# A change to a kernel

A Trainium2 kernel in Tile. Each change is traced through the code before it is run; then its result is given, and at the end why.

## The inputs

From the reference program:

~~~python
D_MODEL = 1024
BATCH = 1
SEQ = 2048
DEPTH = 1
GLA_HEADS = 4
GLA_DK = 64
GLA_DV = 128
GLA_QK_WIDTH = GLA_HEADS * GLA_DK
GLA_WIDTH = GLA_HEADS * GLA_DV
GATE_RANK = 16
GATE_NORMALIZER = 16.0
CHUNK = 64
CONV_WIDTH = D_MODEL // 2
CONV_GROUPS = 8
CONV_K = 3
MIX_WIDTH = GLA_WIDTH + CONV_WIDTH
D_FF = int(math.ceil(8 * D_MODEL / 3 / 256) * 256)
NORM_EPS = 1e-6
COL_Q = GLA_QK_WIDTH
COL_K = GLA_QK_WIDTH
COL_V = GLA_WIDTH
COL_G = GLA_WIDTH
COL_A = GATE_RANK
COL_CB = CONV_WIDTH
COL_CC = CONV_WIDTH
COL_CH = CONV_WIDTH
IN_COLS = COL_Q + COL_K + COL_V + COL_G + COL_A + COL_CB + COL_CC + COL_CH
kernel_name = "hymba_gla_shortconv_block"
_drawn_inputs = setup_inputs
def setup_inputs(seed: int = 0) -> dict:
    key = jax.random.key(seed)
    ks = jax.random.split(key, 16)
    f32 = jnp.float32
    n = lambda k, shape, scale: (jax.random.normal(k, shape, f32) * scale)
    return {
        "x": n(ks[0], (BATCH, SEQ, D_MODEL), 1.0),
        "norm1_g": 1.0 + n(ks[1], (DEPTH, D_MODEL), 0.02),
        "w_in": n(ks[2], (DEPTH, D_MODEL, IN_COLS), D_MODEL ** -0.5),
        "w_gate_up": n(ks[3], (DEPTH, GATE_RANK, GLA_QK_WIDTH), GATE_RANK ** -0.5),
        "b_gate": n(ks[4], (DEPTH, GLA_QK_WIDTH), 0.01),
        "gla_norm_g": 1.0 + n(ks[5], (DEPTH, GLA_DV), 0.02),
        "conv_w": n(ks[6], (DEPTH, CONV_K, CONV_WIDTH), CONV_K ** -0.5),
        "w_out": n(ks[7], (DEPTH, MIX_WIDTH, D_MODEL), MIX_WIDTH ** -0.5),
        "norm2_g": 1.0 + n(ks[8], (DEPTH, D_MODEL), 0.02),
        "w_ffn_gate": n(ks[9], (DEPTH, D_MODEL, D_FF), D_MODEL ** -0.5),
        "w_ffn_up": n(ks[10], (DEPTH, D_MODEL, D_FF), D_MODEL ** -0.5),
        "w_ffn_down": n(ks[11], (DEPTH, D_FF, D_MODEL), D_FF ** -0.5),
        "norm_f_g": 1.0 + n(ks[12], (D_MODEL,), 0.02),
    }
def setup_inputs(seed=0):
    import zlib
    import numpy as np
    out = dict(_drawn_inputs(seed))
    spreads = {}
    factors = {'b_gate': 8.0, 'gla_norm_g': 6.834, 'norm2_g': 4.98, 'norm_f_g': 2.887}
    for name, (base, spread) in spreads.items():
        noise = np.random.default_rng([zlib.crc32(name.encode()), seed]).standard_normal(out[name].shape)
        drawn = base * np.exp(spread * noise) if base else spread * noise
        out[name] = __import__('jax').numpy.asarray(drawn.astype(out[name].dtype))
    for name, factor in factors.items():
        out[name] = (out[name] * factor).astype(out[name].dtype)
    return out
~~~

## The kernel

This version passes the check below. Parts that the changes do not touch are left out, as marked.

~~~python
from contextlib import ExitStack, contextmanager
from collections import deque
from functools import partial
from itertools import chain
import concourse.bass as bass
import concourse.tile as tile
from concourse import mybir
from concourse._compat import with_exitstack
from concourse.masks import make_identity
F32 = mybir.dt.float32
F32R = mybir.dt.float32r
U32 = mybir.dt.uint32
# ... lines 13 to 17 left out
P = 128
D = 1024
SEQ = 2048
PB = 512
NB = SEQ // PB
KD = D // P
PT = PB // P
HEADS = 4
# ... lines 26 to 28 left out
LAST_GROUP = GROUPS[-1]
# ... lines 30 to 37 left out
C_G1, C_G2, C_GF, C_BG, C_GN, C_CW = 0, 8, 16, 24, 26, 27
N_SMALL = 39
@with_exitstack
def tile_hymba_block(ctx, tc, x, xt, win, wa, wgu, wout, wffn, wdown, wdown_first, small, out):
    nc = tc.nc
    act, dve, pool, pe = nc.scalar, nc.vector, nc.gpsimd, nc.tensor
    def pool_of(name, bufs, **kw):
        return ctx.enter_context(tc.tile_pool(name=name, bufs=bufs, **kw))
# ... lines 46 to 54 left out
    mixer = mixing.enter_context(tc.tile_pool(name="mixer", bufs=1))
    mtiny = mixing.enter_context(tc.tile_pool(name="mtiny", bufs=2))
    bx = [mixing.enter_context(tc.tile_pool(name="bx", bufs=11)), None]
    ident = const.tile([P, P], F32, name="ident")
# ... lines 59 to 77 left out
    carry = mixer.tile([P, HEADS, P], F32, name="carry")
# ... lines 79 to 87 left out
    s_kq, s_d, s_v, s_g = scratch("sk", 4), scratch("sd", 2), scratch("sv", 4), scratch("sg", 4)
# ... lines 89 to 99 left out
        for half in range(2)
    ]
    s_h2 = {n: [dram.tile([P, PB], F32, name=f"sf{n}_{k}") for k in range(4)] for n in LATER}
    s_h2p = {
        n: [made_ahead(f"sh{n}_{k}", n) for k in range(4)] for _, n in PRODUCTS
    }
    s_h1 = {
        n: [made_ahead(f"si{n}_{k}", n) for k in range(4)] for _, n in PRODUCTS
    }
    def col(c):
        return sml[:, c : c + 1]
    def bank(name="mm"):
        return ps.tile([P, PB], F32, name=name, tag="mm")
    def tt(name):
        return tp.tile([P, PB], F32, name=name, tag="t")
    def bt(name, shape=(P, PB)):
        return bx[0].tile(list(shape), F32, name=name, tag="b")
    def load(dst, src):
        return nc.sync.dma_start(dst, src)
    def store(dst, src):
        return nc.sync.dma_start(dst, src)
    last_hi, last_lo, raw_loads = [], [], []
    last_out = []
    unit_splits, unsplit = [], []
    @contextmanager
    def behind(marks):
        with ExitStack() as stack:
            for m in marks:
                stack.enter_context(tc.issue_after(m.ins))
            yield
    tails, late, ordered = {}, [], []
    def queued(eng, issue):
        with behind([tails[eng]] if eng in tails else []):
            tails[eng] = issue()
        return tails[eng]
    def catch_up():
        while late:
            last_lo[:] = [queued(dve, late.pop(0))]
    def split_in_order(src, hi, lo, gain=None):
        scale = 1.0 if gain is None else gain
        last_hi[:] = [queued(act, lambda: act.activation(hi, src, AF.Copy, scale=scale))]
        catch_up()
        top = hi.bitcast(F32)
        if gain is None:
            late.append(lambda: dve.tensor_tensor(lo, src, top, ALU.subtract))
        else:
            late.append(
                lambda: dve.scalar_tensor_tensor(lo, src, gain, top, ALU.mult, ALU.subtract)
# ... lines 148 to 159 left out
    def newton(y, v, l, y0):
        dve.tensor_tensor(l, y0, y0, ALU.mult)
        dve.scalar_tensor_tensor(l, l, -0.5, v, ALU.mult, ALU.mult)
        dve.scalar_tensor_tensor(y, l, 1.5, y0, ALU.add, ALU.mult)
    def column_rstd(ssq, n, rb=None):
        rb = ssq if rb is None else rb
        tot = bank("tot")
# ... lines 167 to 169 left out
    def position_rstd(n, *sums, into=()):
        s, rb = bank("rs"), bank("rb_ps")
        tot, v, l = [s[:, i * PT : (i + 1) * PT] for i in range(3)]
        y = tiny.tile([P, PT], F32, name="py", tag="py")[:]
        for t in range(PT):
            for i, ssq in enumerate(sums):
# ... lines 176 to 179 left out
        dve.tensor_scalar(v, tot, 1.0 / n, EPS, ALU.mult, ALU.add)
        rsqrt_by_exponent(v, l, y)
        rep = bt("rep", (P, PT, P))
        last_rep[:] = [
            dve.tensor_copy(rep[:], y.rearrange("p (t c) -> p t c", c=1).to_broadcast([P, PT, P]))
        ]
        for dst in (rb, *into):
            for t in range(PT):
                pe.transpose(dst[:, t * P : (t + 1) * P], rep[:, t, :], ident[:])
        return rb
    def rsqrt_by_exponent(v, l, y):
        li = l.bitcast(I32)
        dve.tensor_scalar(li, v.bitcast(I32), 1, None, ALU.arith_shift_right)
        dve.tensor_scalar(y.bitcast(I32), li, -1, 0x5F3759DF, ALU.mult, ALU.add)
        for _ in range(3):
            dve.tensor_tensor(l, v, y, ALU.mult)
            dve.scalar_tensor_tensor(l, l, -0.5, y, ALU.mult, ALU.mult)
            dve.scalar_tensor_tensor(y, l, 1.5, y, ALU.add, ALU.mult)
    last_rep = []
    def finish_rstd(v, tot, n, rb=None):
        l, y0 = bt("l"), bt("y0")
        act.activation(l[:], tot[:], AF.Ln, bias=eps[:], scale=1.0 / n)
        act.activation(y0[:], l[:], AF.Exp, scale=-0.5)
        dve.tensor_scalar(v[:], tot[:], 1.0 / n, EPS, ALU.mult, ALU.add)
        newton((v if rb is None else rb)[:], v[:], l[:], y0[:])
    background = []
    pace, ahead, hurry = [0], [], []
    def step():
        while background:
            try:
                next(background[0])
                return
            except StopIteration:
                background.pop(0)
    def tick():
        pace[0] += 1
        if pace[0] % 2 == 0 or hurry:
            step()
        elif ahead and pace[0] % 4 == 1:
            next(ahead[0], None)
    def in_turn(one, *others):
        for other in others:
            for _ in other:
                yield
                if next(one, True) is None:
                    yield
        yield from one
    def unhurried():
        hurry.clear()
        yield
    def pause(n):
        for _ in range(n):
            yield
    def drain_background(until=lambda: False):
        while background and not until():
            step()
    def split_op(src):
        o = opp.tile([P, 2, PB], F32R, name="op", tag="op")
        split(src, o[:, 0, :], o[:, 1, :])
        return o
    def no_operands():
        return {b: [] for _, b in PRODUCTS}
    def combine(src, g, rb, put):
        order = [kj for k in range(4) for kj in ((k, 0), (k, 1), (k + 4, 1), (k + 4, 0))]
        ahead = deque()
        def fetch():
            if order:
                k, j = order.pop(0)
                h = bt("h")
                load(h[:], src(k, j))
                ahead.append((k, j, h))
        def quad():
            k, j, h = ahead.popleft()
            fetch()
            return scaled(col(g + k), rb[j], h)
        fetch()
        fetch()
        for k in range(4):
            b11 = quad()
            put("B11", k, b11)
            yield
            b12, t1 = quad(), bt("t1")
            pool.tensor_tensor(t1[:], b12[:], b11[:], ALU.subtract)
            put("T1", k, t1)
            yield
            b22 = quad()
            pool.tensor_tensor(t1[:], b22[:], t1[:], ALU.subtract)
            put("T2", k, t1)
            yield
            pool.tensor_tensor(b12[:], b22[:], b12[:], ALU.subtract)
            put("T3", k, b12)
            yield
            b21 = quad()
            put("B21", k, b21)
            yield
            pool.tensor_tensor(t1[:], b21[:], t1[:], ALU.subtract)
            put("T4", k, t1)
            yield
            put("B22", k, b22)
            yield
    halves = []
    def weight_quarter(src):
# ... lines 282 to 284 left out
        else:
            h = wqp.tile([P, 2, PB], F32R, name="wq", tag="wq")
            if n == PB // 2:
                halves.append(h[:, :, n:])
            h = h[:, :, 0:n]
        split(src, h[:, 0, :], h[:, 1, :])
        catch_up()
        return h
    def raw_weights(src):
        n = src.shape[-1]
        raw = rawp.tile([P, 4 * PB], F32, name="raw", tag="raw")[:, 0 : 4 * n]
        raw = raw.rearrange("p (a n) -> p a n", a=4)
        raw_loads.append(load(raw, src))
        return raw
    def unit_weights(src, raw=None, between=()):
        raw = raw_weights(src) if raw is None else raw
        between = iter(between)
        def others():
            for job in next(between, ()):
                job()
        n = src.shape[-1]
        a11, a12, a22, a21 = [raw[:, i, :] for i in range(4)]
        s1 = rawp.tile([P, PB], F32, name="s1", tag="s1", bufs=1)[:, 0:n]
        w = {"A11": weight_quarter(a11)}
        pool.tensor_tensor(s1, a21, a22, ALU.add)
# ... lines 310 to 312 left out
        others()
        w["S2"] = weight_quarter(a11)
        others()
        w["A12"] = weight_quarter(a12)
        others()
        w["S3"] = weight_quarter(a21)
        others()
        pool.tensor_tensor(a12, a12, a11, ALU.subtract)
        w["S4"] = weight_quarter(a12)
        others()
        w["A22"] = weight_quarter(a22)
        others()
# ... lines 325 to 334 left out
    def unit(src, ops, into=None, onto=None, raw=None, between=()):
        w = unit_weights(src, raw, between)
        if ordered:
            catch_up()
            ordered.clear()
        unit_splits[:] = last_hi + last_lo
        with behind(unit_splits):
            for y, o in unsplit:
                split(y[:], o[:, 0, :], o[:, 1, :])
        unsplit.clear()
        def mul(i, o=None):
            first = o is None
            o = bank() if first else o
            n, m = PRODUCTS[i]
            for k in range(len(ops[m])):
                product_step(o, w[n], ops[m], k, first)
            tick()
            return o
        def plus(t, o):
            dve.tensor_tensor(t[:], o[:], t[:], ALU.add)
            return t
        def copied(name, o, at):
            if onto is not None:
                return plus(onto[at], o)
            t = tt(name) if into is None else into[at]
            last_out[:] = [act.activation(t[:], o[:], AF.Copy)]
            return t
        oa = mul(0)
        c11 = copied("c11", oa, (0, 0))
        ob = mul(1)
        c22 = copied("c22", ob, (1, 1))
        mul(2, oa)
        c12 = copied("c12", oa, (0, 1))
        plus(c11, mul(3))
        mul(4, oa)
        plus(c22, oa)
        mul(5, ob)
        plus(c12, ob)
        mul(6, oa)
        if into is not None or onto is not None:
            copied("c21", oa, (1, 0))
        return [(0, 0, c11, False), (1, 1, c22, False), (0, 1, c12, False), (1, 0, oa, True)]
    def settled(c, in_psum):
        if not in_psum:
            return c
        s = tt("c11")
        act.activation(s[:], c[:], AF.Copy)
        return s
    last_silu = []
    def silu(c, in_psum):
        s = tt("sg") if in_psum else c
        last_silu[:] = [act.activation(s[:], c[:], AF.Silu)]
        return s
    def row_stats(b):
        ssq = mtiny.tile([P, PT, 2], F32, name="ssq", tag="ssq")
        def fetch(t):
            xs = [bt("xn") for _ in range(2)]
            for e, xn in enumerate(xs):
                r0 = b * PB + t * P
                load(xn[:], x[r0 : r0 + P, e * PB : (e + 1) * PB])
            return xs
        nxt = fetch(0)
        yield
        for t in range(PT):
            xs = nxt
            if t + 1 < PT:
                nxt = fetch(t + 1)
            with behind(last_out or unit_splits):
                for e, xn in enumerate(xs):
                    act.activation(xn[:], xn[:], AF.Square, accum_out=ssq[:, t, e : e + 1])
# ... lines 405 to 419 stand in the diff
        h, raw_op, rows, w = {}, {}, {}, {}
        for j in range(2):
            for k in range(KD):
                if j:
                    h[k, j] = bt("h")
                elif k < 4:
                    h[k, j] = tiny.tile(
                        [P, PB], F32, name="h", tag=("ssx0", "ssx1", "rb", "rb")[k],
# ... lines 428 to 431 left out
        def fetch_x(k, j):
            load(h[k, j][:], xt[j, :, k, :])
        def fetch_w(i):
            load(w_raw[:, i, :], win[0][:, i, :])
        def fetch_rows(b, t):
            rows[b, t] = opp.tile([P, 2 * PB], F32, name="xr", tag="op")
            r0 = b * PB + t * P
            load(rows[b, t][:], x[r0 : r0 + P, :])
# ... lines 440 to 471 stand in the diff
            split(src, w[n][:, 0, :], w[n][:, 1, :])
        def operand(k, j):
            x = raw_op[k, j] = opp.tile([P, 2, PB], F32R, name="op", tag="op")
            split_in_order(h[k, j][:], x[:, 0, :], x[:, 1, :], col(C_G1 + k))
        def square(b, t):
            if b not in squares:
                squares[b] = mtiny.tile([P, PT, 2], F32, name="ssq", tag="ssq")
            r = rows[b, t][:]
            queued(
                act,
                lambda: act.activation(
                    r, r, AF.Square, accum_out=squares[b][:, t, 0:1]
                ),
            )
        def first_estimate(b):
            v, l, y = [mtiny.tile([P, PT], F32, name=n, tag=n) for n in ("msq", "rl", "ry")]
            ssq = squares[b][:, :, 0]
            queued(
                dve, lambda: dve.tensor_scalar(v[:], ssq, 1.0 / D, EPS, ALU.mult, ALU.add)
            )
            queued(act, lambda: act.activation(l[:], v[:], AF.Ln))
            queued(act, lambda: act.activation(y[:], l[:], AF.Exp, scale=-0.5))
            return v, l, y
        def spread(v, l, y):
            for f in (
                lambda: dve.tensor_tensor(l[:], y[:], y[:], ALU.mult),
                lambda: dve.scalar_tensor_tensor(l[:], l[:], -0.5, v[:], ALU.mult, ALU.mult),
                lambda: dve.scalar_tensor_tensor(v[:], l[:], 1.5, y[:], ALU.add, ALU.mult),
            ):
                queued(dve, f)
            rep = bt("rep", (P, PT, P))
            for t in range(PT):
                queued(
                    dve,
                    lambda: dve.tensor_copy(
                        rep[:, t, :], v[:, t : t + 1].to_broadcast([P, P])
                    ),
                )
            return rep
        def turn(rep, mark):
            rb = bank("rb_ps")
            with behind([mark]):
                for t in range(PT):
                    done = pe.transpose(rb[:, t * P : (t + 1) * P], rep[:, t, :], ident[:])
            return rb, done
# ... lines 517 to 534 stand in the diff
        def final(n, k, y):
            o = opp.tile([P, 2, PB], F32R, name="op", tag="op")
            ops[n].append(o)
            split(y[:], o[:, 0, :], o[:, 1, :])
        def made(n):
            for k in range(4):
                b11, b12, b21, b22 = h[k, 0], h[k, 1], h[k + 4, 0], h[k + 4, 1]
                y, a, b = {
                    "B11": (b11, None, None), "B21": (b21, None, None), "B22": (b22, None, None),
                    "T1": (b11, b12, b11), "T2": (b11, b22, b11), "T3": (b12, b22, b12),
                    "T4": (b11, b21, b11),
                }[n]
# ... lines 547 to 553 stand in the diff
            pe.matmul(acc[:], q[:, 1, c], x[:, 0, :], start=False, stop=False)
            return pe.matmul(acc[:], q[:, 0, c], x[:, 1, :], start=False, stop=last)
        def column(k, j):
            for r in range(2):
                if k == 0:
                    o[0, r, j] = bank()
# ... lines 560 to 652 stand in the diff
        return y
    def gate_weights():
        raw = bt("wa", (P, KD, 32))
        load(raw[:], wa)
        top = wa_sb[:, 0 : 12 * 32].rearrange("p (k e c) -> p k e c", e=6, c=16)
        low = wa_sb[:, 12 * 32 : 20 * 32].rearrange("p (k e c) -> p k e c", e=4, c=16)
        r0, r1 = raw[:, 0:4, 0:16], raw[:, 4:8, 0:16]
        with behind(unit_splits):
            split(r0, top[:, :, 2, :], top[:, :, 3, :])
            split(r0, top[:, :, 4, :], top[:, :, 5, :])
            split(r1, low[:, :, 2, :], low[:, :, 3, :])
        yield
    def h1_ahead():
        def put(n, k, h):
            if n in WHOLE:
                store(s_h1[n][k][:], h[:])
                return
            hi, lo = [bx[0].tile([P, PB], F32R, name=e, tag="b") for e in ("hi", "lo")]
            split(h[:], hi[:], lo[:])
# ... lines 672 to 679 stand in the diff
        for _, n in PRODUCTS:
            ops[n] = [(load_whole if n in WHOLE else load_pair)(p) for p in src[n]]
        return ops
    def load_whole(src):
        o = opp.tile([P, 2, PB], F32R, name="op", tag="op")
        load(o[:, 1, :].bitcast(F32), src[:])
        split(o[:, 1, :].bitcast(F32), o[:, 0, :], o[:, 1, :])
        return o
    def load_pair(src):
        o = opp.tile([P, 2, PB], F32R, name="op", tag="op")
        load(o[:].bitcast(F32), src[:])
        return o
    def second_factor():
        low = slice(64, 96)
        factor = carry.rearrange("p h c -> p (h c)")
# ... lines 695 to 699 left out
        dve.memset(carry[:], 0.0)
    def gate(half, ops):
        a = bank("a_ps")
        names = "B11", "T1", "B21", "B22"
        for n in names:
            for k in range(4):
                q = {"B11": 3 * k + 1, "T1": 3 * k, "B21": 2 * k + 13, "B22": 2 * k + 12}[n]
                w = wa_sb[:, 32 * q : 32 * q + P]
                for e in range(2):
                    pe.matmul(
                        a[:], w, ops[n][k][:, e, :], start=(n, k, e) == ("B11", 0, 0),
                        stop=n == "B22" and k == 3 and e == 1, skip_group_check=True,
                    )
        stacks = []
        if half == 0:
            second_factor()
        for j in range(2):
            stack = bx[0].tile([96, PB], F32R, name="a_sb", tag="b")
            r, low = [slice(32 * n, 32 * n + 32) for n in (j, 1 - j)]
            act.activation(stack[r, :], a[r, :], AF.Copy)
            act.activation(stack[64:96, :], a[r, :], AF.Copy)
            dve.tensor_tensor(stack[low, :], a[r, :], stack[r, :].bitcast(F32), ALU.subtract)
            stacks.append(stack)
        yield
        for j in range(2):
            small = decays[2 * half + j] = [
                mtiny.tile([P, 2, PT], F32, name=n, tag=n, bufs=4) for n in ("em", "dn", "el")
            ]
            for i in range(2):
                z = bank("z")
                pe.matmul(
                    z[:], wgu_sb[:, i * P : (i + 1) * P], stacks[j][:], start=True, stop=True
                )
                forget_gate(2 * half + j, i, z, *small)
                yield
    def forget_gate(b, i, z, em, dn, el):
        bg = col(C_BG + i)
        t1, t2 = bt("g1"), bt("g2")
        act.activation(t1[:], z[:], AF.Abs, bias=bg)
        dve.tensor_scalar(t2[:], z[:], bg, 0.0, ALU.add, ALU.min)
# ... lines 740 to 742 left out
        for t in range(PT):
            s = slice(t * P, (t + 1) * P)
            dve.tensor_tensor_scan(t1[:, s], ones[:], t2[:, s], 0.0, ALU.mult, ALU.add)
        bs = t1.rearrange("p (a b) -> p a b", b=P)
        dd = t2.rearrange("p (a b) -> p a b", b=P)
        act.activation(em[:, i, :], bs[:, :, 63], AF.Exp, scale=1.0 / 16.0)
        dve.tensor_tensor(dd, bs, bs[:, :, 63:64].to_broadcast([P, PT, P]), ALU.subtract)
        act.activation(el[:, i, :], dd[:, :, P - 1], AF.Exp, scale=1.0 / 16.0)
        dve.tensor_tensor(dn[:, i, :], em[:, i, :], el[:, i, :], ALU.mult)
        store(s_d[b][i][:], t2[:])
# ... lines 753 to 764 stand in the diff
        for i0 in (0, 2):
            for r, j, c, p in next(units):
                store(s_g[2 * half + j][i0 + r][:], silu(c, p)[:])
        background.append(gla_half(half))
        for i0 in (0, 2):
            cc = {(r, j): settled(c, p) for r, j, c, p in next(units)}
            ch = {(r, j): c for r, j, c, _ in next(units)}
            for r in range(2):
                i = i0 + r
                left = halo[:, i, :]
                for j in range(2):
                    s = tp.tile([P, PB + 2], F32, name="u", tag="t")
                    dve.tensor_tensor(s[:, 2:], ch[r, j][:], cc[r, j][:], ALU.mult)
# ... lines 778 to 780 left out
                    act.activation(y[:], s[:, 0:PB], AF.Copy, scale=col(C_CW + i))
                    for n in (1, 2):
                        dve.scalar_tensor_tensor(
                            y[:], s[:, n : n + PB], col(C_CW + 4 * n + i), y[:], ALU.mult, ALU.add
# ... lines 785 to 787 left out
            for r, j, c, _ in next(units):
                y = cc[r, j]
                dve.tensor_tensor(y[:], c[:], y[:], ALU.mult)
                hi = tp.tile([P, PB], F32R, name="hi", tag="t")
                split(y[:], hi[:], y[:].bitcast(F32R))
                dst = s_mix[2 * half + j][i0 + r]
                store(dst[:, 0, :], hi[:].bitcast(F32))
                store(dst[:, 1, :], y[:])
    def gla_half(half):
        chunks = [(b, t) for b in (2 * half, 2 * half + 1) for t in range(PT)]
        with tc.issue_after(last_silu[0].ins):
            tables = act.preload_act_table_set("natural_log_exp_and_others")
        with tc.issue_after(tables.ins):
            nxt = gla_load(*chunks[0])
        o = None
        for n, (b, t) in enumerate(chunks):
            cur = nxt
            s = gla_scores(b, t, *cur)
            yield
            if o is not None:
                gla_finish(*chunks[n - 1], *o)
                yield
            if n + 1 < len(chunks):
                nxt = gla_load(*chunks[n + 1])
            o = gla_outputs(b, t, *s)
            yield
        gla_finish(b, t, *o)
        done.add((b, t))
        yield
    decays = {}
    done = set()
    def gla_load(b, t):
        s = slice(t * P, (t + 1) * P)
        kq, e, vt, g = [bt(n, (P, 4, P)) for n in ("kq", "ee", "vt", "gt")]
        for dst, src in ((kq, s_kq[b]), (e[:, 2:4, :], s_d[b]), (vt, s_v[b]), (g, s_g[b])):
            for i, r in enumerate(src):
                load(dst[:, i, :], r[:, s])
        act.activation(e[:, 0:2, :], e[:, 2:4, :], AF.Exp, scale=-1.0 / 16.0)
        act.activation(e[:, 2:4, :], e[:, 2:4, :], AF.Exp, scale=1.0 / 16.0)
        dve.tensor_tensor(kq[:, 0:2, :], kq[:, 0:2, :], e[:, 0:2, :], ALU.mult)
        dve.scalar_tensor_tensor(
            kq[:, 2:4, :], kq[:, 2:4, :], 0.125, e[:, 2:4, :], ALU.mult, ALU.mult
        )
        return kq, e, vt, g
    def gla_scores(b, t, kq, kt, v, g):
        sc = [ps.tile([P, 2, P], F32, name="sc", tag="mm") for _ in range(2)]
# ... lines 834 to 841 left out
        for i in range(2):
            pe.transpose(kt_ps[:, i, :], kq[:, i, :], ident[:])
        v_ps = ps.tile([P, HEADS, P], F32, name="v_ps", tag="mm")
        for h in range(HEADS):
            pe.transpose(v_ps[:, h, :], v[:, h, :], ident[:])
        act.activation(kt[:, 0:2, :], kt_ps[:], AF.Copy)
        act.activation(v[:], v_ps[:], AF.Copy)
        if b or t:
            em = decays[b][0]
            for h in range(HEADS):
                i, r = h // 2, slice(64 * (h % 2), 64 * (h % 2) + 64)
                act.activation(carry[r, h, :], state[i][r, :], AF.Copy, scale=em[r, i, t : t + 1])
        return kq, kt, v, g
    def gla_outputs(b, t, kq, kt, v, g):
        first = b == 0 and t == 0
        _, dn, el = decays[b]
        o = ps.tile([P, HEADS, P], F32, name="o_ps", tag="mm")
        for h in range(HEADS):
            pe.matmul(o[:, h, :], scores[:, h, :], v[:, h, :], start=True, stop=first)
            if not first:
                pe.matmul(o[:, h, :], kq[:, 2 + h // 2, :], carry[:, h, :], start=False, stop=True)
        if b < NB - 1 or t < PT - 1:
# ... lines 864 to 870 left out
            for i in range(2):
                last = el[:, i, t : t + 1]
                if first:
                    dve.tensor_scalar(state[i][:], kv[:, i, :], last, None, ALU.mult)
                else:
                    kvs = mtiny.tile([P, P], F32, name="kvs", tag="kvs", bufs=1)
                    dve.tensor_scalar(kvs[:], kv[:, i, :], last, None, ALU.mult)
# ... lines 878 to 880 left out
        ssq, l, y0 = [mtiny.tile([P, HEADS], F32, name=n, tag=n) for n in ("hsq", "hl", "hy")]
# ... lines 882 to 898 left out
    def plain_weights(src, n):
        raw = rawp.tile([P, 4, PB], F32, name="raw", tag="raw")
# ... lines 901 to 916 left out
    def out_proj(half, ops, ahead=None, rest=None):
        ssq = []
# ... lines 919 to 955 left out
    def h2_first(ssq, ops):
        for _ in range(6):
            yield
        rb = []
        for j in range(2):
            rb.append(tiny.tile([P, PB], F32, name="rb2", tag="rb"))
# ... lines 962 to 969 left out
    def h2_rest(ops):
        hs = deque()
        order = [(n, k) for n in LATER[:-1] for k in range(4)]
        def fetch():
            if order:
                n, k = order.pop(0)
                h = bt("h")
                load(h[:], s_h2[n][k][:])
                hs.append((n, h))
        for _ in range(4):
# ... lines 980 to 993 left out
        rb = []
# ... lines 995 to 1005 left out
        ops, loads = no_operands(), raw_loads[-2]
        for _, n in PRODUCTS:
# ... lines 1008 to 1042 left out
    def ffn_down(half):
# ... lines 1044 to 1046 left out
        for u, m0 in enumerate(GROUPS):
            ms = range(m0, m0 + (3 if u else 2))
            last = m0 == LAST_GROUP
            if last:
                drain_background()
            raw = None
            if u:
                raw = raw_weights(wdown[4 * u - 4])
# ... lines 1055 to 1063 left out
            for d0 in range(0, KD, 2):
# ... lines 1065 to 1077 left out
                xs = []
                if u < 3:
                    for d in (d0, d0 + 1):
                        xs.append((y[d, u - 1], bt("x1")))
                        load(xs[-1][1][:], s_x1[2 * half + u - 1][d][:])
                if last and half and d0 == KD - 2:
# ... lines 1084 to 1086 left out
                unit(src, ops, onto=onto, raw=None if d0 else raw)
                for r, j in ((0, 0), (1, 1), (0, 1), (1, 0)):
                    yy = onto[r, j]
                    if last and half:
                        sum_squares(ssq[j], yy, j not in begun)
                        begun.add(j)
                    elif last:
                        store(s_x1[2 * half + j][d0 + r][:], yy)
                for yy, x1 in xs:
                    pool.tensor_tensor(yy, x1[:], yy, ALU.add)
        if half == 0:
            ahead[:] = [finish_later(half)]
    def finish_later(half):
        for j in range(2):
            ssq = tiny.tile([P, PB], F32, name="ssx0", tag="ssx0", bufs=1)
            for d in range(KD):
                y = bt("y")
                load(y[:], s_x1[2 * half + j][d][:])
                yield
                sum_squares(ssq, y[:], d == 0)
            yield
            rb = position_rstd(D, ssq)
            for d in range(KD):
                y = bt("y")
                load(y[:], s_x1[2 * half + j][d][:])
                yield
                dve.scalar_tensor_tensor(y[:], y[:], col(C_GF + d), rb[:], ALU.mult, ALU.mult)
                store(out[2 * half + j, :, d, :], y[:])
    def last_unit(src, ops, b12, y, ssq):
        raw = raw_weights(src)
        w = [weight_quarter(raw[:, i, :]) for i in (0, 1, 3, 2)]
        columns = (ops["B11"], ops["B21"]), (b12, ops["B22"])
        def gain(d, j):
            return act.activation(y[d, j], y[d, j], AF.Copy, scale=col(C_GF + d))
        totals = [bank("rs") for _ in range(2)]
        def add_up(j, ssq, first):
            for t in range(PT):
# ... lines 1124 to 1127 left out
        def factors(j):
            v, y0 = [tiny.tile([P, PT], F32, name="py", tag="py") for _ in range(2)]
            l = totals[j][:, PT : 2 * PT]
            dve.tensor_scalar(v[:], totals[j][:, 0:PT], 1.0 / D, EPS, ALU.mult, ALU.add)
            rsqrt(v[:], v[:], l, y0[:])
            rep = bt("rep", (P, PT, P))
            c = v.rearrange("p (t c) -> p t c", c=1)
            last_rep[:] = [dve.tensor_copy(rep[:], c.to_broadcast([P, PT, P]))]
            return rep
        def spread(j, rep):
            rb = bank("rb_ps")
            for t in range(PT):
                turned = pe.transpose(rb[:, t * P : (t + 1) * P], rep[:, t, :], ident[:])
            act.activation(ssq[j][:], rb[:], AF.Copy)
            return rb, turned
        def scale(j, d, rb):
            eng, by = (dve, rb) if rb is not None else (pool, ssq[j])
            eng.tensor_tensor(y[d, j], y[d, j], by[:], ALU.mult)
            store(out[2 + j, :, d, :], y[d, j])
        for d in range(KD - 2):
# ... lines 1148 to 1152 left out
        for j in range(2):
            for r in range(2):
                o = bank()
                for i in range(2):
                    with ExitStack() as stack:
                        if j or r or i:
                            stack.enter_context(tc.issue_after(done.ins))
                        if j and r and i:
                            rb, done = spread(0, rep)
# ... lines 1162 to 1170 left out
                yy = y[KD - 2 + r, j]
                added = dve.tensor_tensor(yy, o[:], yy, ALU.add)
                q[j] = tt("q")
                with tc.issue_after(tables.ins):
                    act.activation(q[j][:], yy, AF.Square)
                gain(KD - 2 + r, j)
                if not r:
                    pool.tensor_tensor(ssq[j][:], ssq[j][:], q[j][:], ALU.add)
                if j and not r:
                    add_up(0, ssq[0], True)
                    add_up(0, q[0], False)
                    rep = factors(0)
        for d in (4, 7):
            with tc.issue_after(added.ins):
                scale(0, d, rb)
        add_up(1, q[1], False)
        rep = factors(1)
        rb1, _ = spread(1, rep)
        for d in range(KD):
            scale(1, d, None if d in (2, 5) else rb1)
    act.preload_act_table_set("natural_log_exp_and_others")
    ops, raw, between = opening()
# ... lines 1193 to 1201 stand in the diff
    drain_background(lambda: len(background) < 2)
    ops = load_pairs(s_h1)
    background.append(gate(1, ops))
    in_proj(1, ops)
    drain_background(lambda: (1, PT - 1) in done)
    ssq = out_proj(0, build_mix(0))
    drain_background(lambda: (3, PT - 1) in done)
    h2 = no_operands()
    ssq = out_proj(1, build_mix(1), h2_first(ssq, h2), h2_rest(h2))
    ahead.append(h2_ahead(ssq))
    mixing.close()
    bx[:] = [
        ctx.enter_context(tc.tile_pool(name=n, bufs=bufs, reuse_waits="tile"))
        for n, bufs in (("fx", 11), ("fo", 3))
    ]
    for half in range(2):
# ... lines 1218 to 1220 left out
    for _ in ahead[0]:
        pass
_INS = ["x", "xt", "win", "wa", "wgu", "wout", "wffn", "wdown", "wdown_first", "small"]
_OUTS = [((NB, P, KD, PB), "float32")]
def _layout(i):
# ... lines 1226 to 1233 left out
    def unit(m, c0, c1):
        t0, t1 = tiles(m, c0), tiles(m, c1)
        quads = [t0[:4], t0[4:], t1[4:], t1[:4]]
        return np.stack(quads).transpose(2, 0, 1, 3).reshape(P, 4, PB)
    win = [unit(w, s, s + P) for s in (k, q, v, v + 256, g, g + 256)]
    for i0 in (0, 256):
        win += [unit(w, s + i0, s + i0 + P) for s in (cc, ch, cb)]
    wa = np.zeros((P, KD, 32), w.dtype)
    wa[:, :, :16] = w[:, a : a + 16].reshape(KD, P, 16).transpose(1, 0, 2)
    wgu = np.zeros((4, 32, 256), w.dtype)
    wgu[:, :16] = np.asarray(i["w_gate_up"])[0]
    wg, wu = np.asarray(i["w_ffn_gate"])[0], np.asarray(i["w_ffn_up"])[0]
    ff = []
    for m in range(NF // 2):
        ff += [unit(s, 2 * m * P, (2 * m + 1) * P) for s in (wg, wu)]
    def stream(m, n, group):
        t = np.stack([tiles(m, d * P) for d in range(KD)])
        t = t.reshape(KD // group, group, -1, P, P).transpose(0, 2, 1, 3, 4).reshape(n, 16, P, P)
        return t.transpose(0, 2, 1, 3).reshape(n, P, 4, PB)
    wd = np.asarray(i["w_ffn_down"])[0]
    def down(m0, n):
        us = []
        for d0 in range(0, KD, 2):
            t0, t1 = [tiles(wd, (d0 + e) * P)[2 * m0 : 2 * (m0 + n)] for e in range(2)]
            us.append(np.stack([t0[0::2], t0[1::2], t1[1::2], t1[0::2]]))
# ... lines 1259 to 1269 left out
    return {
        "x": c(x),
        "xt": c(x.reshape(NB, PB, KD, P).transpose(0, 3, 2, 1)),
        "win": c(np.stack(win)),
        "wa": wa,
        "wgu": wgu.reshape(P, 256),
# ... lines 1276 to 1281 left out
def kernel(**inputs):
# ... lines 1283 to 1285 left out
    from concourse import mybir as _mybir
    from concourse.bass_utils import run_bass_kernel_spmd as _run
# ... lines 1288 to 1290 left out
    for name in _INS:
        a = given[name]
        arrays[f"in_{name}_dram"] = a
        args.append(
            nc.dram_tensor(
# ... lines 1296 to 1298 left out
    for i, (shape, dtype) in enumerate(_OUTS):
        dt = _mybir.dt.from_np(_np.dtype(dtype))
        args.append(nc.dram_tensor(f"out_{i}_dram", shape, dt, kind="ExternalOutput").ap())
# ... lines 1302 to 1306 left out
~~~

## The check

Each version is built for the chip and then run in the instruction-level simulator with its race detector on. The run must end, and the outputs must be finite and agree with the reference within bounds. A version can fail by a data race, a semaphore race, a deadlock, NaN or inf, wrong values, a read of memory that it has not written, or a refusal by the build. The simulator fills memory that was never written with NaN and refuses most reads of bytes that still belong to an earlier tile. Tile gives a tile its slot at its first write; tiles of one tag take their slots in the order in which the code first writes them, while other ready work may be reordered; a deadlock over slots is found when the kernel is built.

## Change 1, to the kernel above

~~~diff
--- before.py
+++ after.py
@@ -405,15 +405,18 @@
             yield
         dve.tensor_tensor(ssq[:, :, 0], ssq[:, :, 0], ssq[:, :, 1], ALU.add)
         squares[b] = ssq
-    def rows_rstd(ssq):
+    def rows_rstd(ssq, rb):
         v, l, y = [mtiny.tile([P, PT], F32, name=n, tag=n) for n in ("msq", "rl", "ry")]
         dve.tensor_scalar(v[:], ssq, 1.0 / D, EPS, ALU.mult, ALU.add)
         rsqrt_by_exponent(v[:], l[:], y[:])
-        rb_ps, rep = bank("rb_ps"), bt("rep", (P, PT, P))
+        rep = bt("rep", (P, PT, P))
         for t in range(PT):
             dve.tensor_copy(rep[:, t, :], y[:, t : t + 1].to_broadcast([P, P]))
-            pe.transpose(rb_ps[:, t * P : (t + 1) * P], rep[:, t, :], ident[:])
-        return rb_ps
+        yield
+        rb.append(bank("rb_ps"))
+        for t in range(PT):
+            pe.transpose(rb[0][:, t * P : (t + 1) * P], rep[:, t, :], ident[:])
+        yield
     rbs, squares = {}, {}
     def opening():
         w_raw = rawp.tile([P, 4, PB], F32, name="raw", tag="raw")
@@ -440,32 +443,18 @@
         warm = bank("warm")
         for _ in range(12):
             pe.matmul(warm[:, 0:P], ones[:], ones[:], start=True, stop=True)
-        fetch_w(0)
-        fetch_x(0, 0)
-        fetch_w(3)
-        for k in (1, 2, 3):
-            fetch_x(k, 0)
-        fetch_w(1)
-        fetch_x(4, 0)
-        fetch_w(2)
-        fetch_x(5, 0)
-        for t in (0, 1):
-            fetch_rows(0, t)
-        for k in (6, 7):
-            fetch_x(k, 0)
-        for t in (2, 3):
-            fetch_rows(0, t)
-        for k in range(KD):
+        for what, i in (
+            (fetch_w, 0), (fetch_x, (0, 0)), (fetch_w, 3), (fetch_x, (1, 0)), (fetch_x, (2, 0)),
+            (fetch_w, 1), (fetch_rows, (0, 0)), (fetch_x, (3, 0)), (fetch_w, 2),
+            (fetch_x, (4, 0)), (fetch_rows, (0, 1)), (fetch_x, (5, 0)), (fetch_rows, (0, 2)),
+            (fetch_x, (6, 0)), (fetch_x, (7, 0)), (fetch_x, (0, 1)), (fetch_rows, (0, 3)),
+        ):
+            what(*i) if isinstance(i, tuple) else what(i)
+        for k in range(1, KD):
             fetch_x(k, 1)
-        raw = raw_weights(win[1])
+        raws = {1: raw_weights(win[1])}
         for t in range(PT):
             fetch_rows(1, t)
-        raw2 = raw_weights(win[2])
-        for i in range(6):
-            load(
-                carry[16 * i : 16 * i + 16, 0:2, :],
-                wgu[0:16, :].rearrange("p (h c) -> p h c", c=P),
-            )
         ordered.append(True)
         def weight(n, src):
             w[n] = wqp.tile([P, 2, PB], F32R, name="wq", tag="wq")
@@ -517,18 +506,18 @@
         def keep(b, rb):
             rbs[b] = bt("rb")
             queued(act, lambda: act.activation(rbs[b][:], rb[:], AF.Copy))
-        def normed(k, j):
+        def normed(k, j, rb):
             y = h[k, j][:]
             queued(
                 dve,
                 lambda: dve.scalar_tensor_tensor(
-                    y, y, col(C_G1 + k), rbs[j][:], ALU.mult, ALU.mult
+                    y, y, col(C_G1 + k), rb[:], ALU.mult, ALU.mult
                 ),
             )
-        def out(o, dst, j):
+        def out(o, dst, j, r):
             c = tt("c")
             queued(dve, lambda: dve.tensor_tensor(c[:], o[:], rbs[j][:], ALU.mult))
-            store(dst[:], c[:])
+            store(dst[0][j][dst[1] + r][:], c[:])
         def difference(y, a, b):
             queued(dve, lambda: dve.tensor_tensor(y[:], a[:], b[:], ALU.subtract))
         ops = no_operands()
@@ -547,7 +536,7 @@
                 if a is not None:
                     difference(y, a, b)
                 final(n, k, y)
-        o = {(u, r, j): None for u in range(2) for j in range(2) for r in range(2)}
+        o = {}
         def step3(acc, q, k, x, first, last):
             c = slice(k % 4 * P, (k % 4 + 1) * P)
             pe.matmul(acc[:], q[:, 0, c], x[:, 0, :], start=first, stop=False)
@@ -560,93 +549,108 @@
                 q = w[(("A11", "A12"), ("A21", "A22"))[r][k // 4]]
                 last = step3(o[0, r, j], q, k, raw_op[k, j], k == 0, k == KD - 1)
             return last
+        def second(u, j, i):
+            for r in range(2):
+                if i == 0:
+                    o[u, r, j] = bank()
+                q = w[(("A11", "A12"), ("A21", "A22"))[r][i]]
+                for k in range(4 * i, 4 * i + 4):
+                    last = step3(o[u, r, j], q, k, raw_op[k, j], k == 0, k == KD - 1)
+            return last
+        def outs(u, j):
+            for r in range(2):
+                out(o[u, r, j], ((s_kq, 0), (s_kq, 2), (s_v, 0))[u], j, r)
+        def weights(u, *names):
+            for n in names:
+                weight(n, raws[u][:, ("A11", "A12", "A22", "A21").index(n), :])
         weight("A11", w_raw[:, 0, :])
         operand(0, 0)
         weight("A21", w_raw[:, 3, :])
-        for k in (1, 2, 3):
-            operand(k, 0)
+        operand(1, 0)
+        operand(2, 0)
         weight("A12", w_raw[:, 1, :])
+        square(0, 0)
+        operand(3, 0)
+        weight("A22", w_raw[:, 2, :])
         operand(4, 0)
-        weight("A22", w_raw[:, 2, :])
+        square(0, 1)
         operand(5, 0)
-        square(0, 0)
-        square(0, 1)
+        square(0, 2)
         operand(6, 0)
         operand(7, 0)
-        square(0, 2)
+        operand(0, 1)
         square(0, 3)
         catch_up()
         for k in range(KD):
             column(k, 0)
-        operand(0, 1)
         est = first_estimate(0)
         operand(1, 1)
         operand(2, 1)
         rep = spread(*est)
         catch_up()
-        for k in range(3):
+        for k in range(2):
             mark = column(k, 1)
-        rb, turned = turn(rep, mark)
-        operand(3, 1)
-        keep(0, rb)
-        operand(4, 1)
-        operand(5, 1)
-        normed(0, 0)
-        operand(6, 1)
-        normed(1, 0)
-        operand(7, 1)
+        rb0, turned = turn(rep, mark)
+        for k in range(3, KD):
+            operand(k, 1)
         catch_up()
         with behind([turned]):
-            for k in range(3, KD):
+            for k in range(2, KD):
                 column(k, 1)
-        normed(2, 0)
-        out(o[0, 0, 0], s_kq[0][0], 0)
-        normed(3, 0)
-        out(o[0, 1, 0], s_kq[0][1], 0)
-        for n, i in (("A11", 0), ("A21", 3)):
-            weight(n, raw[:, i, :])
+        weights(1, "A11", "A21")
+        catch_up()
+        keep(0, rb0)
+        for k in range(KD):
+            normed(k, 0, rb0)
+        outs(0, 0)
+        for t in range(PT):
+            square(1, t)
+        weights(1, "A12", "A22")
+        for t in range(PT):
+            fetch_rows(2, t)
+        est = first_estimate(1)
         made("B11")
-        square(1, 0)
-        square(1, 1)
-        for n, i in (("A12", 1), ("A22", 2)):
-            weight(n, raw[:, i, :])
-        square(1, 2)
-        square(1, 3)
-        for k in range(4, KD):
-            normed(k, 0)
-        est = first_estimate(1)
         catch_up()
         rep = spread(*est)
-        def second(j, i):
-            for r in range(2):
-                if i == 0:
-                    o[1, r, j] = bank()
-                q = w[(("A11", "A12"), ("A21", "A22"))[r][i]]
-                for k in range(4 * i, 4 * i + 4):
-                    last = step3(o[1, r, j], q, k, raw_op[k, j], k == 0, k == KD - 1)
-            return last
-        rb, turned = turn(rep, second(0, 0))
-        keep(1, rb)
+        rb1, turned = turn(rep, second(1, 0, 0))
+        keep(1, rb1)
         with behind([turned]):
             for j, i in ((0, 1), (1, 0), (1, 1)):
-                second(j, i)
-        for k in range(4):
-            normed(k, 1)
-        for r in range(2):
-            out(o[0, r, 1], s_kq[1][r], 1)
-        for k in range(4, KD):
-            normed(k, 1)
+                second(1, j, i)
+        for t in range(PT):
+            square(2, t)
+        raws[2] = raw_weights(win[2])
+        for t in range(PT):
+            fetch_rows(3, t)
+        for k in range(KD):
+            normed(k, 1, rb1)
+        outs(0, 1)
         made("T1")
+        catch_up()
+        outs(1, 0)
+        weights(2, "A11", "A21")
+        catch_up()
+        for t in range(PT):
+            square(3, t)
+        second(2, 0, 0)
+        weights(2, "A12", "A22")
+        catch_up()
+        outs(1, 1)
+        raw3 = raw_weights(win[3])
+        made("T2")
+        catch_up()
+        for j, i in ((0, 1), (1, 0), (1, 1)):
+            second(2, j, i)
+        made("B21")
+        catch_up()
+        outs(2, 0)
+        made("T3")
         between = [
-            [partial(made, "T2")],
-            [partial(out, o[1, r, 0], s_kq[0][2 + r], 0) for r in range(2)],
-            [partial(made, "B21")],
-            [partial(out, o[1, r, 1], s_kq[1][2 + r], 1) for r in range(2)]
-            + [partial(made, "T3")],
-            [partial(made, "B22")],
+            [],
+            [partial(made, "B22"), partial(outs, 2, 1)],
             [partial(made, "T4")],
         ]
-        return ops, raw2, between
+        return ops, raw3, between
     def scaled(g, rb, h, into=None):
         y = h if into is None else into
         dve.scalar_tensor_tensor(y[:], h[:], g, rb[:], ALU.mult, ALU.mult)
@@ -672,8 +676,9 @@
             for e, y in enumerate((hi, lo)):
                 store(s_h1[n][k][:, e, :], y[:].bitcast(F32))
         for b in (2, 3):
-            rbs[b] = rows_rstd(squares[b][:, :, 0])
-            yield
+            rb = []
+            yield from rows_rstd(squares[b][:, :, 0], rb)
+            rbs[b] = rb[0]
         yield from combine(lambda k, j: xt[2 + j, :, k, :], C_G1, (rbs[2], rbs[3]), put)
     def load_pairs(src):
         ops = no_operands()
@@ -753,12 +758,12 @@
     def in_proj(half, ops, raw=None, between=()):
         def units():
             if half == 0:
-                yield unit(win[2], ops, raw=raw, between=between)
-            for u in range(0 if half else 3, 12):
+                yield unit(win[3], ops, raw=raw, between=between)
+            for u in range(0 if half else 4, 12):
                 yield unit(win[u], ops)
         units = units()
         for dst, i0 in ((s_kq, 0), (s_kq, 2), (s_v, 0), (s_v, 2)):
-            if half == 0 and dst is s_kq:
+            if half == 0 and (dst is s_kq or i0 == 0):
                 continue
             for r, j, c, p in next(units):
                 store(dst[2 * half + j][i0 + r][:], settled(c, p)[:])
@@ -1193,9 +1198,7 @@
     hurry.append(True)
     background.extend(
         [
-            pause(1), gate_weights(), pause(5), in_turn(gate(0, ops), row_stats(2), row_stats(3)),
-            unhurried(),
-            h1_ahead(),
+            gate_weights(), gate(0, ops), unhurried(), h1_ahead(),
         ]
     )
     in_proj(0, ops, raw, between)
~~~

### Trace

**1. The hunks.**
- H1: `rows_rstd` becomes a generator. It copies `rep` ("b"), yields, takes a "mm" bank, then transposes.
- H2: the loads are reordered. `raw2` and six loads of `wgu` into `carry[0:96, 0:2, :]` are removed.
- H3: `normed` reads a PSUM `rb`. `out` stores to `dst[0][j][dst[1] + r]`.
- H4: `o = {}`.
- H5: `second(u, j, i)`, `outs` and `weights` are added. Unit 2 (`s_v` rows 0, 1) moves into the opening. Rows of blocks 2 and 3 go through tag "op", with `squares[2]` and `squares[3]` (tag "ssq", `mtiny` bufs=2). `raw3` and a three-entry `between` are returned.
- H6: `h1_ahead` drives the generator.
- H7: `in_proj` half 0 starts at `win[3]` and skips `(s_v, 0)`.
- H8: the background loses the pauses, `in_turn` and `row_stats`.

**2. H2, the removed loads into `carry`.** Who reads those bytes?
- `second_factor` runs in `gate` under `if half == 0`. It forms `factor = carry.rearrange("p h c -> p (h c)")` and `low = slice(64, 96)`, and ends in `dve.memset(carry[:], 0.0)`.
- The removed loop ran i = 0..5 and wrote partitions 0-15, 16-31, ... 80-95, with `0:2` of 128 columns each. That is 256 columns, the width of `wgu.reshape(P, 256)` and of `wgu_sb[:, i * P : (i + 1) * P]` for i = 0, 1.
- It therefore filled 96 partitions by 256 columns, matching the 96-partition `stacks[j]` that `wgu_sb` multiplies. `low` is the top third of the same range.
- The other printed writer of `carry` is `act.activation(carry[r, h, :], state[i][r, :], ...)` in `gla_scores`. It runs under `if b or t`, after the gate has produced `decays`.
- The diff adds no load of `wgu` and leaves lines 695-699 unchanged. A view named `factor`, made just before the tile is zeroed, serves only to use what `carry` held. The removed block was the only printed writer before that point.
- Lines 695-699, 59-77 and 79-87 are left out, so the reading instruction is not printed.
- On the printed lines, `factor[0:96, 0:256]` has no writer before the memset. `carry` is a named tile of `mixer` (bufs=1), and its first printed write is now the memset that follows the use of `factor`.

**3. Form of that failure.** The check names a read of unwritten memory as a failure class of its own. If the read were let through, the NaN fill would pass to `wgu_sb`, `z`, the decays and every GLA output. The read comes first in either case. The fault does not depend on the schedule: `gate(0, ops)` is in the background list and is stepped by `tick` inside the first `unit`.

**4. H5, PSUM banks.** The Trainium skill, "PSUM — Partial Sum Buffer", gives 8 banks of 2 KiB per partition, and each `bank()` of 512 fp32 fills one. The bufs of `ps` is left out, so 8 is the upper bound. Live "mm" tiles in write order:
- `warm` has no reader and is freed early.
- `column(0, 0)` takes o000 and o010, `column(0, 1)` takes o001 and o011, and `turn` takes `rb0`: 5.
- `normed(k, 0, rb0)` ×8 and `outs(0, 0)` free three: 2.
- `second(1, 0, 0)` adds 2, `rb1` adds 1, `second(1, 1, 0)` adds 2: 7.
- `normed(k, 1, rb1)`, `outs(0, 1)` and `outs(1, 0)` free five: 2.
- `second(2, 0, 0)` brings 4, `outs(1, 1)` leaves 2, `second(2, 1, 0)` brings 4, `outs(2, 0)` leaves 2.

The old code also held seven at this point, but its `rb` was freed by `keep` alone. Now `rb1` waits for the `normed` chain on VectorE, which takes no bank itself, so no cycle over banks is seen. In `unit(win[3])`, `outs(2, 1)` runs in `between` before any `mul`.

**5. H3, operands.** `scalar_tensor_tensor(y, y, col, rb[:])` has one PSUM tensor input, within the one-input limit of that same page. `keep` on ScalarE and `normed` on VectorE read the same bank. Two engines on one bank collide even as readers, but Tile serializes same-bank pairs of engines within a tensor, and nothing here is a critical section. `out` reads `o` from PSUM and `rbs[j]` from SBUF, written by `keep(0, rb0)` before `outs(0, 0)` and by `keep(1, rb1)` before `outs(0, 1)`.

**6. Store indices.**
- u=0 gives `s_kq[j][0..1]`, u=1 gives `s_kq[j][2..3]`, and u=2 gives `s_v[j][0..1]`. This matches `win` order (k, q, v, v+256).
- In H7, half 0 skips the first three pairs, and `(s_v, 2)` takes `win[3]`. Units 4..11 are 8: two for g and six for the convolution.
- Half 1 uses all 12 units: 4 + 2 + 6.

Every row of `s_kq`, `s_v` and `s_g` has one writer.

**7. In-place order on `h`.** `operand(k, j)` splits `h[k, j]` before `normed` overwrites it, and each batch has its `catch_up()` first. `made` runs B11, T1, T2, B21, T3, B22, T4. T1 needs `normed(k, 1)` and follows it. T2 reads b11 after T1, T3 overwrites b12 after T1 used it, and T4 reads b11 after T2. This is the sequence of `combine`.

**8. Tag "ssq", two slots, four tiles.**
- `squares[0]` is freed by `first_estimate(0)` and `squares[1]` by `first_estimate(1)`. Both precede `square(2, t)` in code.
- `squares[2]` and `squares[3]` then hold both slots until `h1_ahead`, and no further "ssq" tile is written in between.
- `square` writes `[:, t, 0:1]` and `rows_rstd` reads `[:, :, 0]`, so column 1 is never read.

**9. Tags "op", "wq", "raw".** The 16 `raw_op` tiles now live until `second(2, 1, 1)`. Meanwhile `made` adds B11, T1 and T2, and B21 is written after those matmuls are traced: 28 tiles plus transient row tiles. The final operand set is 7 × 4 = 28.
- If the pool had exactly 28 slots, the rows of block 3 are freed by `square(3, t)` before T2 needs slots.
- B21 waits for `raw_op` tiles, which `second(2, ·)` frees after `weights(2, ...)`, traced earlier on ScalarE.
- `weights(2, "A11", "A21")` may wait on unit-1 matmuls, which need nothing later.
- `raws[2]` needs the slot of `w_raw`, freed long before.

The pool sizes are left out, so a slot deadlock is possible but not shown.

**10. H1, H6, H8.** `rb[0]` exists after the generator ends, and both banks are written before `combine` reads them. `gate_weights` now runs at the first `tick`, with `unit_splits` set before `mul(0)`. `gate(0)` uses `ops` B22, made in `between` before any `mul`. During the unit at most `oa`, `ob` and one transient bank are live, plus `a` or `z`, which fits.

**11. Weighing.** A build deadlock (step 9) would come first but no printed line establishes it. The missing fill of `carry` (steps 2 and 3) holds on every schedule, subject to the unprinted body of `second_factor`. The forecast is a read of never-written `carry` bytes in the first gate, with NaN as the secondary form.

Verdict before the run: it reads memory that it has not written, or goes out of bounds (chance of passing: 10 in 100).

### Result

The version read memory that it had not written, or went out of bounds.

~~~text
RuntimeError: Attempt to read data for sbuf tensor carry_106 (id: 14) accessed memory that's uninitialized
~~~

## Trying a fix

Step 2 found this fault: the message names `carry`, the tile whose only printed fill before `second_factor`, the six loads of `wgu`, the change deleted. A repair must fill those 96 partitions again before the gate; the loads return after `fetch_rows(1, t)`, close to their old place.

~~~diff
--- before.py
+++ after.py
@@ -456,4 +456,9 @@
         for t in range(PT):
             fetch_rows(1, t)
+        for i in range(6):
+            load(
+                carry[16 * i : 16 * i + 16, 0:2, :],
+                wgu[0:16, :].rearrange("p (h c) -> p h c", c=P),
+            )
         ordered.append(True)
         def weight(n, src):
~~~

The loads fill partitions 0 to 95 and 256 columns, and they are traced before `gate(0, ops)`, so Tile makes the reader wait for them. `carry` exists already, so no new space or slot is taken. The build got past slot allocation, so a slot deadlock is unlikely. What remains is a value or race fault later in the run that the stop at `carry` hid; the traced indices and order of use speak against one. Chance of passing: 88 in 100.

The patched version passed the check.

The pass confirms that the missing fill of `carry` was the fault: nothing else was patched, and no second fault showed. It does not show the unprinted reading lines, and the patched version was not run on a chip. The patch cures the fault. It gives up only the removal of the six loads; the new operand order, unit 2 in `opening` and the new background list stay. Another place in `opening` would also precede the gate.

## Why change 1 failed

The rule comes from the check: a version can fail by a read of memory that it has not written, as here. Before the change, the six loads in `opening` were traced ahead of the gate, so Tile ordered the read behind them.

The outputs would likely be wrong on a chip too (not run). No other load of `wgu` is printed, so the read of `carry` would get stale SBUF bytes. How those bytes reach `wgu_sb` is not printed.

The trace in hindsight. Step 2 decided it. It inferred the read from the name `factor` and the matching 96 × 256 shape, because the reading lines are left out.

Step 7, "This is the sequence of `combine`", holds for the chain T1, T2, T3, T4. The full order differs: `combine` puts B11, T1, T2, T3, B21, T4, B22.

Step 9, "The 16 `raw_op` tiles now live until `second(2, 1, 1)`", is false: only `raw_op[4..7, 1]` do. `raw_op[0..3, 0]` end at `second(2, 0, 0)`, traced before `made("T2")`, so 12 + 12 = 24 are needed there, not 28. The traced order does reach 28 at T1: 16 `raw_op` tiles, 8 of B11 and T1, and the 4 rows of block 3.

Step 4, "The old code also held seven at this point", is false by the step's own way of counting: the old `keep(1, rb)` is traced before `second(1, 0)` takes its two banks, so the old peak there is 2 + 2 + 2 = 6.

Steps 4 and 9 rested on unprinted pool sizes. The build found no slot deadlock, and the patched version keeps the same bank and slot use.

To carry over. When a change drops a load or another write, find each later reader of its destination. A tile such as `carry` can serve as staging for weights before its memset, so confirm that a write that covers the bytes read is still traced ahead of that first read.
